# A change to a kernel

A Trainium2 kernel in Tile. Each change is traced through the code before it is run; then its result is given, and at the end why.

## The inputs

From the reference program:

~~~python
D_MODEL = 1024
BATCH = 1
SEQ = 256
DEPTH = 1
D_RNN = 1024
RNN_BLOCKS = 16
RNN_BW = D_RNN // RNN_BLOCKS
CONV_W = 4
LRU_C = 8.0
N_HEADS = 16
N_KV = 4
HEAD_DIM = 64
GROUP = N_HEADS // N_KV
WINDOW = 128
BLOCK_Q = 128
Q_DIM = N_HEADS * HEAD_DIM
KV_DIM = N_KV * HEAD_DIM
N_EXPERTS = 32
TOP_K = 4
D_FF = 1024
SWIGLU_LIMIT = 7.0
SWIGLU_ALPHA = 1.702
MOE_BLOCK = 128
EPS = 1e-6
SPLITS = (D_RNN, D_RNN, Q_DIM, KV_DIM, KV_DIM, D_MODEL, D_MODEL)
D_IN = sum(SPLITS)
kernel_name = "hybrid_rglru_swa_sink_moe_block"
_drawn_inputs = setup_inputs
def setup_inputs(seed: int = 0) -> dict:
    key = jax.random.key(seed)
    ks = jax.random.split(key, 24)
    f32 = jnp.float32
    L = DEPTH
    def nrm(k, shape, scale):
        return jax.random.normal(k, shape, f32) * scale
    def gain(k, shape):
        return 1.0 + 0.05 * jax.random.normal(k, shape, f32)
    u = jax.random.uniform(ks[12], (L, D_RNN), f32, 0.9, 0.999)
    sig = u ** (1.0 / LRU_C)
    rg_lambda = jnp.log(sig) - jnp.log1p(-sig)
    return {
        "x": nrm(ks[0], (BATCH, SEQ, D_MODEL), 1.0),
        "c": nrm(ks[1], (BATCH, D_MODEL), 1.0),
        "w_ada": nrm(ks[2], (L, D_MODEL, 6 * D_MODEL), 0.5 * D_MODEL ** -0.5),
        "b_ada": nrm(ks[3], (L, 6 * D_MODEL), 0.02),
        "norm_pre_mix": gain(ks[4], (L, D_MODEL)),
        "norm_post_mix": gain(ks[5], (L, D_MODEL)),
        "norm_pre_ffn": gain(ks[6], (L, D_MODEL)),
        "norm_post_ffn": gain(ks[7], (L, D_MODEL)),
        "w_in": nrm(ks[8], (L, D_MODEL, D_IN), D_MODEL ** -0.5),
        "b_in": nrm(ks[9], (L, D_IN), 0.02),
        "conv_w": nrm(ks[10], (L, CONV_W, D_RNN), CONV_W ** -0.5),
        "conv_b": nrm(ks[11], (L, D_RNN), 0.02),
        "rg_w_a": nrm(ks[13], (L, RNN_BLOCKS, RNN_BW, RNN_BW), RNN_BW ** -0.5),
        "rg_b_a": nrm(ks[14], (L, D_RNN), 0.02),
        "rg_w_x": nrm(ks[15], (L, RNN_BLOCKS, RNN_BW, RNN_BW), RNN_BW ** -0.5),
        "rg_b_x": nrm(ks[16], (L, D_RNN), 0.02),
        "rg_lambda": rg_lambda,
        "attn_sinks": nrm(ks[17], (L, N_HEADS), 0.5),
        "w_o_rnn": nrm(ks[18], (L, D_RNN, D_MODEL), D_RNN ** -0.5),
        "w_o_attn": nrm(ks[19], (L, Q_DIM, D_MODEL), Q_DIM ** -0.5),
        "w_out": nrm(ks[20], (L, D_MODEL, D_MODEL), D_MODEL ** -0.5),
        "router_w": nrm(ks[21], (L, D_MODEL, N_EXPERTS), D_MODEL ** -0.5),
        "router_b": nrm(ks[22], (L, N_EXPERTS), 0.01),
        "moe_w1": nrm(jax.random.fold_in(ks[23], 0), (L, N_EXPERTS, D_MODEL, 2 * D_FF), D_MODEL ** -0.5),
        "moe_b1": nrm(jax.random.fold_in(ks[23], 1), (L, N_EXPERTS, 2 * D_FF), 0.02),
        "moe_w2": nrm(jax.random.fold_in(ks[23], 2), (L, N_EXPERTS, D_FF, D_MODEL), D_FF ** -0.5),
        "moe_b2": nrm(jax.random.fold_in(ks[23], 3), (L, N_EXPERTS, D_MODEL), 0.02),
    }
def setup_inputs(seed=0):
    import zlib
    import numpy as np
    out = dict(_drawn_inputs(seed))
    spreads = {}
    factors = {'norm_post_ffn': 4.123,
     'rg_b_a': 8.0,
     'rg_b_x': 8.0,
     'attn_sinks': 4.331,
     'router_b': 3.359,
     'moe_b1': 8.0,
     'moe_b2': 8.0}
    for name, (base, spread) in spreads.items():
        noise = np.random.default_rng([zlib.crc32(name.encode()), seed]).standard_normal(out[name].shape)
        drawn = base * np.exp(spread * noise) if base else spread * noise
        out[name] = __import__('jax').numpy.asarray(drawn.astype(out[name].dtype))
    for name, factor in factors.items():
        out[name] = (out[name] * factor).astype(out[name].dtype)
    return out
~~~

## The kernel

This version passes the check below. Parts that the changes do not touch are left out, as marked.

~~~python
import math
from contextlib import ExitStack
import concourse.bass as bass
import concourse.tile as tile
from concourse import mybir
from concourse._compat import with_exitstack
F32 = mybir.dt.float32
F32R = mybir.dt.float32r
I32 = mybir.dt.int32
AF = mybir.ActivationFunctionType
OP = mybir.AluOpType
AX = mybir.AxisListType
ENG = mybir.EngineType
P = 128
D = 1024
S = 256
KC = D // P
NH = 16
E = 32
CAP = 64
ROUNDS = ((0, CAP), (64, 32), (96, 64), (160, 64), (224, 32))
# ... lines 22 to 28 stand in the diff
NEG = -1.0e30
PLAN = {0: ('', 'g0 s1'), 1: ('', 'h0 c1 s0 c0'), 2: ('A', 'g1 m1 A'), 3: ('R1 A M00 m0', 'h1 A R0 X00'), 4: ('d1 M01', 's3 X01'), 5: ('d0 M02', 'X02 E00 D0 A M10 A'), 6: ('', 'M11 N00 X10 M12'), 7: ('E01 s2 X11 N01', 'X12 T000 A'), 8: ('P00 T010', 'E10 c2 A T011'), 9: ('P01 m2', 'N10 c3 E11'), 10: ('', 'N11 D1 g3 q0 q1 S0 T100'), 11: ('P10 A T110', 'R2 T111 g2 m3'), 12: ('R3 P11', 'h2 A'), 13: ('S1', 'h3 d2 D2 d3 D3 A'), 14: ('', 'q2 S2 q3 y0 S3'), 15: ('A y2', ''), 16: ('y1', 'A'), 17: ('', 'A y3'), 19: ('', 'A A')}
ISSUE = {-1: 'wwaww', 0: 'aw', 2: 'w', 5: 'a', 8: 'aw', 11: 'w', 14: 'aa', 19: 'aw', 21: 'w', 22: 'aw', 28: 'w', 29: 'w', 31: 'w', 33: 'a', 36: 'aa', 37: 'aw', 42: 'w', 43: 'wawwa', 49: 'w', 50: 'w', 52: 'awa', 54: 'w', 60: 'w', 64: 'e', 69: 'ww', 71: 'e', 72: 'e', 74: 'e', 76: 'eee'}
BIG = 3.0e38
VEC = {}
_o = 0
for _n, _w in (("b_ada", 48), ("n_pre_mix", 8), ("n_post_mix", 8), ("n_pre_ffn", 8), ("n_post_ffn", 8),
               ("b_xr", 8), ("b_gr", 8), ("b_q", 8), ("b_k", 2), ("b_ga_r", 8), ("b_ga_a", 8),
               ("cw0", 8), ("cw1", 8), ("cw2", 8), ("cw3", 8), ("cb", 8), ("rba", 8), ("rbx", 8), ("lam", 8)):
    VEC[_n] = (_o, _w)
# ... lines 39 to 43 left out
def tile_hybrid_block(ctx: ExitStack, tc: tile.TileContext, x_in, c, vecs, rows, w_ada, w_g1, w_qk, w_v, w_gate,
                      w_bd, w_or, w_oa, w_o, w_router, w1, b1, w2, b2, out):
    nc = tc.nc
    consts = ctx.enter_context(tc.tile_pool(name="consts", bufs=1))
    big = ctx.enter_context(tc.tile_pool(name="big", bufs=1))
    ring = ctx.enter_context(tc.tile_pool(name="ring", bufs=RING))
    sm = ctx.enter_context(tc.tile_pool(name="sm", bufs=2))
    psum = ctx.enter_context(tc.tile_pool(name="psum", bufs=1, space=bass.MemoryType.PSUM))
    before_experts = ExitStack()
    tmp = before_experts.enter_context(tc.tile_pool(name="tmp", bufs=5))
    ctx.enter_context(tc.manual_schedule())
    def wtile(src, shape, queue=nc.sync):
        t = ring.tile([P] + list(shape), F32, name="w", tag="w")
        queue.dma_start(out=t, in_=src)
        return t
    def rtile(shape, name):
        return ring.tile([P] + list(shape), F32, name=name, tag="w")
    def t2(shape=(512,), parts=P, name="t2"):
        return tmp.tile([parts] + list(shape), F32, name=name, tag="t2")
    def bank(tag, shape=(512,), parts=P):
        return psum.tile([parts] + list(shape), F32, name="bank_" + tag, tag=tag, bufs={"p": 3, "a": 5}[tag])
    x = big.tile([P, 2, D], F32, name="x", tag="x")
    cs = rtile((2, D), "cs")
    cb, sc_ = cs[:, 0], cs[:, 1]
    nc.sync.dma_start(out=cb, in_=bass.AP(tensor=c.tensor, offset=c.offset, ap=[[0, P], [1, D]]))
    for t in range(2):
        nc.sync.dma_start(out=x[:, t], in_=x_in[:, t])
    wada = [ring.tile([P, 2, D], F32, name="w", tag="w")]
    for n in range(2):
        nc.sync.dma_start(out=wada[0][:, n], in_=w_ada[0, :, n])
    vec = tmp.tile([P, NVEC], F32, name="vec", bufs=1)
    nc.scalar.dma_start(out=vec, in_=vecs)
    def v(name, j=None):
        o, w = VEC[name]
        return vec[:, o:o + w] if j is None else vec[:, o + j:o + j + 1]
    small = consts.tile([P, 8], F32, name="small")
    eps, warm, ssq, nv, den_g = [small[:, i:j] for i, j in ((0, 1), (1, 2), (2, 4), (4, 6), (6, 8))]
    nc.vector.memset(eps, EPS)
    zero = t2((512,), name="zero")
    nc.vector.memset(zero, 0.0)
    b = bank("p")
    for _ in range(WARM):
        nc.tensor.matmul(b, zero[:, :P], zero, start=True, stop=True)
    diff = t2((P,), name="diff")
    nc.gpsimd.iota(diff, pattern=[[1, P]], base=0, channel_multiplier=-1, allow_small_or_imprecise_dtypes=True)
    ident = consts.tile([P, P], F32, name="ident")
    nc.vector.tensor_scalar(ident, diff, 0.0, None, op0=OP.is_equal)
    iota = consts.tile([P, S], F32, name="iota")
    nc.gpsimd.iota(iota, pattern=[[1, S]], base=0, channel_multiplier=0, allow_small_or_imprecise_dtypes=True)
    nd = t2((P + S,), name="nd")
    nd0, nd1 = nd[:, :P], nd[:, P:]
    nc.gpsimd.iota(nd0, pattern=[[1, P]], base=0, channel_multiplier=-1, allow_small_or_imprecise_dtypes=True)
    nc.gpsimd.affine_select(out=nd0, in_=nd0, pattern=[[-1, P]], compare_op=OP.is_ge, fill=NEG, base=0,
                            channel_multiplier=1)
    nc.gpsimd.iota(nd1, pattern=[[1, S]], base=-P, channel_multiplier=-1, allow_small_or_imprecise_dtypes=True)
    nc.gpsimd.affine_select(out=nd1, in_=nd1, pattern=[[-1, S]], compare_op=OP.is_ge, fill=NEG, base=P,
                            channel_multiplier=1)
    nc.gpsimd.affine_select(out=nd1, in_=nd1, pattern=[[1, S]], compare_op=OP.is_ge, fill=NEG, base=-1,
                            channel_multiplier=-1)
# ... lines 103 to 105 left out
    lt = consts.tile([P, 4, 8], F32, name="lt")
    ada = consts.tile([P, 48], F32, name="ada")
    junk = rtile((2, D), "junk")
    nc.scalar.activation(junk[:, 0], x[:, 0], AF.Square, accum_out=ssq[:, 0:1])
    nc.vector.scalar_tensor_tensor(junk[:, 1], x[:, 1], 1.0, x[:, 1], op0=OP.mult, op1=OP.mult,
                                   accum_out=ssq[:, 1:2])
    def ada_dot(wt, n, j):
        nc.vector.scalar_tensor_tensor(wt[:, n], wt[:, n], 1.0, sc_, op0=OP.mult, op1=OP.mult,
                                       accum_out=ada[:, j:j + 1])
    rt = sm.tile([P, 2], F32, name="rs")
    nc.scalar.activation(rt, ssq, AF.Sqrt, bias=eps, scale=1.0 / D)
    nc.vector.reciprocal(rt, rt)
    xn = rtile((2, D), "xn")
    nc.scalar.activation(xn[:, 0], x[:, 0], AF.Copy, scale=rt[:, 0:1])
    nc.vector.tensor_scalar(xn[:, 1], x[:, 1], rt[:, 1:2], None, op0=OP.mult)
    ada_dot(wada[0], 0, 0)
    xnT = rtile((KC, S), "xnT")
    for i in range(4):
        b = bank("a", (2, S))
        for n in range(2):
            for t in range(2):
                nc.tensor.transpose(b[:, n, t * P:(t + 1) * P], xn[:, t, (2 * i + n) * P:(2 * i + n + 1) * P], ident)
        nc.scalar.activation(xnT[:, 2 * i:2 * i + 2], b, AF.Copy)
# ... lines 129 to 131 left out
    scb = consts.tile([P, KC], F32, name="scb")
    ada_dot(wada[0], 1, 8)
    o_, _ = VEC["b_ada"]
    nc.vector.tensor_scalar(scb, vec[:, o_ + 8:o_ + 16], 1.0, None, op0=OP.add)
    hT = {}
    am = consts.tile([P, 2, KC], F32, name="am")
    xr = big.tile([P, KC, S + 3], F32, name="xr", tag="A")
    nc.vector.memset(xr[:, :, 0:3], 0.0)
    def split(w, pool=True, mid=lambda: None):
        hi, lo = [ring.tile([P, 2 * D], F32R, name=n_, tag="w") for n_ in ("hi", "lo")]
        parts = []
        for h in range(2):
            c_ = slice(h * D, (h + 1) * D)
            nc.scalar.activation(hi[:, c_], w[:, c_], AF.Copy)
            if h == 0:
                mid()
            (nc.gpsimd if h and pool else nc.vector).tensor_tensor(lo[:, c_], w[:, c_], hi[:, c_], op=OP.subtract)
            parts.append((hi[:, c_], lo[:, c_]))
        return parts
    THREE = ((0, 0), (0, 1), (1, 0))
    def mm3(o, w, z, start, stop, **kw):
        for i, (m, n) in enumerate(THREE):
            nc.tensor.matmul(o, w[m], z[n], start=start and i == 0, stop=stop and i == 2, **kw)
    hTh = big.tile([P, KC, S], F32R, name="hTh", tag="h")
    hTl = ring.tile([P, KC, S], F32R, name="hTl", tag="w")
    def split_h(k):
        nc.scalar.activation(hTh[:, k], hT[k], AF.Copy)
        nc.vector.tensor_tensor(hTl[:, k], hT[k], hTh[:, k], op=OP.subtract)
    def lru_scales():
        z, q, p = lt[:, 0], lt[:, 1], lt[:, 2]
        nc.vector.tensor_scalar(q, z, 2.0, None, op0=OP.add)
# ... lines 163 to 166 left out
        for n in (15, 13, 11, 9, 7, 5, 3):
            nc.vector.scalar_tensor_tensor(p, p, 1.0 / n, q, op0=OP.add, op1=OP.mult)
        nc.vector.scalar_tensor_tensor(p, p, 1.0, z, op0=OP.add, op1=OP.mult)
# ... lines 170 to 177 left out
    for k in range(KC):
# ... lines 179 to 194 left out
        if k < PLAIN:
            for f in range(16):
                nc.tensor.matmul(g1(f), wt[:, f * P:(f + 1) * P], hT[k], start=k == 0 and f % 2 == 0, stop=False,
                                 skip_group_check=True)
# ... lines 199 to 214 left out
    def mm_pair(w, z, mid, late=False):
        b = bank("p", (2, S))
        turns = [(n, i, k) for n in range(2) for i in range(3) for k in range(KC)]
        if late:
            turns.sort(key=lambda t: t[2])
        for j, (n, i, k) in enumerate(turns):
# ... lines 221 to 223 left out
            nc.tensor.matmul(b[:, n], w[n][m][:, k * P:(k + 1) * P], z[l][:, k],
                             start=k == 0 and i == 0 and (n == 0 or not late), stop=k == KC - 1 and i == 2,
                             skip_group_check=True)
# ... lines 227 to 284 left out
    def rnn_gates(u, bb):
        _, r_, i_, a_ = unit(u)
# ... lines 287 to 323 left out
    def y_parts(u):
        c_ = slice(2 * u, 2 * u + 2)
        y = gr[:, c_]
        if not yr:
            yr.extend(ring.tile([P, KC, S], F32R, name="yr", tag="w") for _ in range(2))
# ... lines 329 to 334 left out
    def att_mm(pr, st):
        blk, gs = STEPS[st]
        n = P * (blk + 1)
        bb = [bank("a", (len(gs), n)) for _ in range(2)]
# ... lines 339 to 368 left out
    def att_exp(pr, half):
        if half == 0:
            nc.scalar.activation(ess[pr], ess[pr], AF.Exp)
        for blk, gs in STEPS:
            t = att_tile(pr, half, blk, gs[0])
            for i, g in enumerate(gs):
                h = half * 4 + g
                nc.scalar.activation(t[:, i], t[:, i], AF.Exp, bias=nms[pr][:, blk, h:h + 1],
                                     accum_out=dens[pr][:, blk, h:h + 1])
    def att_norm(pr, half):
        den = dens[pr][:, :, half * 4:half * 4 + 4]
        nc.vector.tensor_tensor(den, den, ess[pr][:, :, half * 4:half * 4 + 4], op=OP.add)
        nc.vector.reciprocal(den, den)
        for blk, gs in STEPS:
            t = att_tile(pr, half, blk, gs[0])
            nc.gpsimd.tensor_tensor(t, t, den[:, blk, gs[0]:gs[0] + len(gs), None].to_broadcast(list(t.shape)),
                                    op=OP.mult)
    pTs = {}
    def att_turn(pr, blk, kbs):
        for kb in kbs:
            for half in range(2):
                b = bank("a", (4, P))
                for g in range(4):
                    t = att_tile(pr, half, blk, 0 if blk == 0 else g // 2 * 2)
                    gi = g if blk == 0 else g % 2
                    nc.tensor.transpose(b[:, g], t[:, gi, kb * P:(kb + 1) * P], ident)
                pT = pTs[kb, half] = t2((4, P))
                if half == 0:
                    nc.scalar.activation(pT, b, AF.Copy)
                else:
                    nc.vector.tensor_copy(pT, b)
    def att_apply(pr, blk):
        o = bank("a", (4, P))
# ... lines 402 to 406 left out
        if not ya:
            ya.append(big.tile([P, KC, S], F32R, name="ya", tag="q"))
            ya.append(ring.tile([P, KC, S], F32R, name="ya", tag="w"))
        hi, lo = [t[:, pr * 4:pr * 4 + 4, blk * P:(blk + 1) * P] for t in ya]
        nc.scalar.activation(hi, o, AF.Copy)
        nc.vector.tensor_tensor(lo, o, hi, op=OP.subtract)
# ... lines 413 to 415 left out
    order = [(E // 2 + i) % E for i in range(E)]
    w_in_, whl, w1_first = {}, {}, []
    rest = [*range(8, 12), *range(16, 20), *range(12, 16), *range(20, 24)]
    order_a = list(rest)
    assert "".join(ISSUE.values()).count("w") == NW and "".join(ISSUE.values()).count("a") == len(rest)
    def issue(point):
        for kind in ISSUE.get(point, ""):
            if kind == "e":
                w1_first.append(wtile(w1[order[0], len(w1_first)], (2 * D,)))
            elif kind == "a":
                m = order_a[len(late)]
                late[m] = wtile(w_ada[m], (2, D))
# ... lines 428 to 446 left out
    row = tmp.tile([P, NROW], F32, name="row", bufs=1)
    nc.sync.dma_start(out=cb, in_=w_bd)
    nc.sync.dma_start(out=row, in_=bass.AP(tensor=rows.tensor, offset=rows.offset, ap=[[0, P], [1, NROW]]))
    rw = tmp.tile([P, KC, E], F32, name="rw", bufs=1)
# ... lines 451 to 457 left out
    def run(tasks):
        for task in tasks.split():
            kind, n = task[0], [int(z) for z in task[1:]]
            if kind == "A":
                ada_run(rest.pop(0))
# ... lines 463 to 472 left out
            else:
                {"s": conv_start, "c": conv, "g": gelu, "h": gelu2, "d": decay, "D": decay2, "q": mult_sqrt, "S": scan,
                 "y": y_parts, "E": att_exp, "N": att_norm, "P": att_apply}[kind](*n)
    mgp = []
    def merge_a(i, b):
        c_ = slice(2 * i, 2 * i + 2)
        nc.vector.scalar_tensor_tensor(mg[:, c_], mgate[0][:, c_], 1.0, b, op0=OP.add, op1=OP.mult)
    def merge_r(i, b):
        if not mgp:
            mgp.extend(big.tile([P, KC, S], F32R, name="mgp", tag=tag) for tag in ("sgr", "gr"))
        c_ = slice(2 * i, 2 * i + 2)
        t = t2((2, S))
        nc.vector.scalar_tensor_tensor(t, mgate[1][:, c_], 1.0, b, op0=OP.add, op1=OP.mult)
        nc.vector.tensor_tensor(mg[:, c_], mg[:, c_], t, op=OP.add)
        nc.scalar.activation(mgp[0][:, c_], mg[:, c_], AF.Copy)
        nc.vector.tensor_tensor(mgp[1][:, c_], mg[:, c_], mgp[0][:, c_], op=OP.subtract)
# ... lines 489 to 491 left out
    for i in range(22):
        if i == 14:
            mg = big.tile([P, KC, S], F32, name="mg", tag="h")
        mid, after = PLAN.get(i, ("", ""))
        step(i, evac[i], lambda: run(mid))
        if i == 0:
            for f in range(8):
                b_ = g1b[4 + f // 2][:, (f % 2) * S:(f % 2 + 1) * S]
                nc.vector.tensor_scalar(gr[:, f], b_, v("b_gr", f), None, op0=OP.add)
        run(after)
    nc.vector.tensor_tensor(ada[:, 16:48], ada[:, 16:48], vec[:, o_ + 16:o_ + 48], op=OP.add)
    gm, a2, gf, sh2 = ada[:, 16:24], ada[:, 32:40], ada[:, 40:48], ada[:, 24:32]
    nc.vector.tensor_tensor(gm, gm, v("n_post_mix"), op=OP.mult)
    nc.vector.scalar_tensor_tensor(a2, a2, 1.0, v("n_pre_ffn"), op0=OP.add, op1=OP.mult)
    nc.vector.tensor_tensor(gf, gf, v("n_post_ffn"), op=OP.mult)
    def spread(dst, col):
        for i in range(2):
            b = bank("p")
            for n in range(4):
                k = 4 * i + n
                nc.tensor.transpose(b[:, n * P:(n + 1) * P], col[:, k:k + 1].to_broadcast([P, P]), ident)
            nc.scalar.activation(dst(i), b, AF.Copy)
    rws = big.tile([P, 2, D], F32, name="rws", tag="h")
# ... lines 515 to 528 stand in the diff
    top = consts.tile([P, 2, 8], F32, name="top")
    mk = consts.tile([P, 2, E + 4], F32, name="mk")
    gate = consts.tile([P, 2, E], F32, name="gate")
    gslot = consts.tile([P, 4], F32, name="gslot")
    mask = consts.tile([P, 2, E], F32, name="mask")
    pos = consts.tile([P, 2, E], F32, name="pos")
    sums = consts.tile([P, 2, 4], F32, name="sums")
    cnt = consts.tile([1, E], I32, name="cnt")
    mixb = {(t, h): bank("a") for t in range(2) for h in range(2)}
    def halves(h):
        return slice(h * 512, (h + 1) * 512)
    def w_out(t, ks):
        for h in range(2):
            for k in ks:
# ... lines 543 to 545 left out
    def square(src, t, i):
        j = t2()
        nc.scalar.activation(j, src, AF.Square, accum_out=sums[:, t, i:i + 1])
    def first_half(t, i, e=EPS):
        part = sm.tile([P, 1], F32, name="part")
        nc.vector.tensor_scalar(part, sums[:, t, i:i + 1], 1.0 / D, e, op0=OP.mult, op1=OP.add)
        return part
    def rstd2(t, i, part=None):
        part = first_half(t, i) if part is None else part
        r = sm.tile([P, 1], F32, name="rs2")
        nc.scalar.activation(r, sums[:, t, i + 1:i + 2], AF.Sqrt, bias=part, scale=1.0 / D)
        nc.vector.reciprocal(r, r)
        return r
    def residual(t, mid=lambda: None):
        m = [t2() for _ in range(2)]
# ... lines 561 to 567 left out
        for h in range(2):
            s = halves(h)
            nc.vector.scalar_tensor_tensor(x[:, t, s], m[h], r, x[:, t, s], op0=OP.mult, op1=OP.add)
            square(x[:, t, s], t, 2 + h)
        for h in range(2):
            s = halves(h)
            nc.vector.tensor_tensor(ht[:, t, s], x[:, t, s], rws[:, 1, s], op=OP.mult)
# ... lines 575 to 577 left out
    def norm2(t, part, mid=lambda: None):
        mid()
        r = rstd2(t, 2, part)
        nc.vector.tensor_scalar(ht[:, t, halves(0)], ht[:, t, halves(0)], r, None, op0=OP.mult)
        nc.scalar.activation(ht[:, t, halves(1)], ht[:, t, halves(1)], AF.Copy, scale=r)
    def turn_h2(t):
        for h in range(2):
            b = bank("p", (4, P))
            for n in range(4):
                nc.tensor.transpose(b[:, n], ht[:, t, (4 * h + n) * P:(4 * h + n + 1) * P], ident)
            if h == 0:
                nc.vector.tensor_copy(h2T[:, t, 0:4], b)
            else:
                nc.scalar.activation(h2T[:, t, 4:8], b, AF.Copy)
    def shifts():
        b = bank("p", (E,))
        for k in range(KC):
            nc.tensor.matmul(b, sh2[:, k:k + 1].to_broadcast([P, P]), rw[:, k], start=k == 0, stop=k == KC - 1)
        nc.vector.tensor_tensor(row[:, 272:304], row[:, 272:304], b, op=OP.add)
    def logits(t):
        lb = bank("p", (E,))
# ... lines 599 to 601 left out
    def choose(t, lb):
        nc.vector.tensor_tensor(lg[:, t, :E], lb, row[:, 272:304], op=OP.add)
        nc.vector.max(out=top[:, t], in_=lg[:, t, :E])
        nc.vector.memset(top[:, t, 4:8], -BIG)
        nc.vector.match_replace(out=mk[:, t], in_to_replace=top[:, t], in_values=lg[:, t], imm_value=BIG)
        nc.vector.tensor_scalar(mask[:, t], mk[:, t, :E], 1.0e38, None, op0=OP.is_ge)
    def number(t):
        pb = bank("p", (E,))
# ... lines 610 to 612 left out
        nc.vector.scalar_tensor_tensor(pos[:, t], pb, 1.0, mask[:, t], op0=OP.add, op1=OP.mult)
        nc.vector.tensor_scalar(pos[:, t], pos[:, t], -1.0, None, op0=OP.add)
    def weigh():
        nc.vector.tensor_scalar(nv, top[:, :, 0], -1.0, None, op0=OP.mult)
        for t in range(2):
            nc.scalar.activation(gate[:, t], lg[:, t, :E], AF.Exp, bias=nv[:, t:t + 1])
        for t in range(2):
            nc.vector.scalar_tensor_tensor(gate[:, t], gate[:, t], 1.0, mask[:, t], op0=OP.mult, op1=OP.mult,
                                           accum_out=den_g[:, t:t + 1])
        nc.vector.reciprocal(den_g, den_g)
# ... lines 623 to 634 stand in the diff
        xg, pms = xgs[b]
        if ps is None:
# ... lines 637 to 646 stand in the diff
                nc.scalar.activation(xg[:, f].rearrange("p e s -> p (e s)"), ps[:, n], AF.Identity, bias=sh2[:, f:f + 1])
        return ps
    for i in range(22, 26):
        step(i, None)
        if i < 24:
            for t in range(2):
                w_out(t, range(2 * i - 44, 2 * i - 42))
        if i == 22:
            shifts()
            spread(lambda i: rws[:, 0, halves(i)], gm)
# ... lines 657 to 659 left out
    def keep_warm(n):
        for _ in range(n):
            nc.tensor.matmul(warm_b, ident, rws[:, 0, halves(0)], start=True, stop=True)
    b0 = order[0] // 4
    pm0 = t2((2, 4, CAP))
# ... lines 665 to 669 left out
    warm_b = bank("a")
# ... lines 671 to 680 left out
    pss = [gather(b0, i, (0,), bank("a", (2, 4 * CAP))) for i in range(2)]
    choose(1, lb)
    number(1)
    pss += [gather(b0, i, (0,), bank("a", (2, 4 * CAP))) for i in range(2, 4)]
    slots(b0, 1, pm0[:, 1])
    xgs[b0] = (big.tile([P, KC, 4, CAP], F32, name="xg", tag="A" if b0 % 2 else "gr"), pm0)
    gather(b0, 0, (1,), pss[0])
    nb = bank("p", (E,), 1)
    for t in range(2):
        nc.tensor.matmul(nb, ones[:, 0:1], mask[:, t], start=t == 0, stop=t == 1)
    nc.vector.tensor_copy(cnt, nb)
    at_end = sorted(order[:AGAIN] + order[-2:])
    assert at_end == list(range(at_end[0], at_end[0] + AGAIN + 2))
    most = consts.tile([1, 1], I32, name="most")
# ... lines 695 to 732 stand in the diff
                    nc.tensor.matmul(o[q * w:(q + 1) * w, :n_], xk(k), w1t[k][:, c0:c0 + n_], start=k == 0,
                                     stop=k == KC - 1)
        return bb
    def swiglu(bb, r=0):
        n_ = shape(r)[3]
        g, l = [b[:, :n_] for b in bb]
        gl, s, li = t3("gl", (n_,)), t3("ys", (n_,)), t3("aT" if r else "li", (n_,))
        nc.vector.tensor_scalar(gl, g, LIMIT, None, op0=OP.min)
        nc.scalar.activation(s, gl, AF.Sigmoid, scale=ALPHA)
        nc.vector.tensor_scalar(li, l, LIMIT, -LIMIT, op0=OP.min, op1=OP.max)
        nc.vector.scalar_tensor_tensor(li, li, 1.0, gl, op0=OP.add, op1=OP.mult)
        nc.vector.tensor_tensor(li, li, s, op=OP.mult)
        return li
    def turned(li):
        n = li.shape[-1] // P
        ps = bank("p", (n, P))
        for j in range(n):
            nc.tensor.transpose(ps[:, j], li[:, j * P:(j + 1) * P], ident)
        return ps
    def turn(li, aT):
# ... lines 753 to 764 stand in the diff
        for t in range(2):
# ... lines 766 to 777 stand in the diff
        for k in ks:
            lhs = aT[:, k % j_, k // j_ * w:(k // j_ + 1) * w]
# ... lines 780 to 807 stand in the diff
                b = bank("p")
                nc.tensor.matmul(b, gT[:E, t * P:(t + 1) * P], b2s[h], start=True, stop=True)
                nc.scalar.activation(ff[:, t, halves(h)], b, AF.Copy)
    engines = [ENG.PE, ENG.Activation, ENG.DVE]
    def more(n, r, body):
        with tc.If(n > ROUNDS[r][0]):
            body(r)
            if r + 1 < len(ROUNDS):
                more(n, r + 1, body)
    def w1_load(e, spaces=()):
        ts = w1_first if e == order[0] else []
        for k in range(len(ts), KC):
            if k < KC - len(spaces):
                ts.append(wtile(w1[e, k], (2 * D,)))
            else:
                t = big.tile([P, 2 * D], F32, name="w", tag=spaces[k - KC])
                nc.sync.dma_start(out=t, in_=w1[e, k])
                ts.append(t)
        return ts
    def w2_load(e):
        ts = [wtile(w2[e, k], (2, D)) for k in range(3 if e == order[-1] else 4)]
        if e == order[-1]:
            ts.append(rtile((2, D), "w"))
            for i in range(2):
                nc.sync.dma_start(out=ts[3][:, i], in_=w2[e, 3, :, i])
        return ts
    def first_more(e, r, w1t):
# ... lines 835 to 841 stand in the diff
        combine(G, second(held[e % 2, r], w2t, G, y=shared[0] if shared else None, r=r), r)
    held, act, num, w1ts, w2ts, spare, shared = {}, {}, {}, {}, {}, [], []
    e = order[0]
    w1ts[e] = w1_load(e)
    bb = None
    xk = lambda e: lambda k: xgs[e // 4][0][:, k, e % 4]
    gather(b0, 1, (1,), pss[1])
    bb = first(e, xk(e), w1ts[e], range(0, 2))
    gather(b0, 2, (1,), pss[2])
    bb = first(e, xk(e), w1ts[e], range(2, 4), bb)
    gather(b0, 3, (1,), pss[3])
    bb = first(e, xk(e), w1ts[e], range(4, 8), bb)
    weigh()
    act[e] = swiglu(bb)
# ... lines 856 to 883 stand in the diff
            bias2(gT)
            halls = [big.tile([P, 4, P], F32, name="held", tag=tag) for tag in "kv"]
            hall = big.tile([P, 4, 4, P], F32, name="held", tag="sgr")
            halls += [hall[:, i] for i in range(4)]
# ... lines 888 to 905 stand in the diff
    with tc.If(some > CAP):
        spare[:] = [bank("a"), bank("a")]
# ... lines 908 to 913 stand in the diff
            again = nc.values_load(cnt[:, f:f + 1], engines=every, min_val=0, max_val=S,
                                   skip_runtime_bounds_check_because="a count of the tokens")
            with tc.If(again > CAP):
                for k in range(KC):
                    nc.scalar.dma_start(out=flat[k], in_=w1[f, k])
                first_more(f, 1, flat)
                more(again, 2, lambda r: first_more(f, r, flat))
                for k in range(4):
# ... lines 922 to 929 stand in the diff
    aT_e = t3("aT", (4, P))
    turn(act[e], aT_e)
    y = second(aT_p, w2ts[p_], Gs[0], range(2, 4), y)
    fb = {(t, h): bank("a") for t in range(2) for h in range(2)}
    for (t, h), b in fb.items():
        nc.tensor.matmul(b, ident, ff[:, t, halves(h)], start=True, stop=False, skip_group_check=True)
    def combine_last(G, ys, stop):
        for i, t, h in ((0, 0, 0), (0, 0, 1), (0, 1, 0), (1, 0, 0), (1, 0, 1), (0, 1, 1), (1, 1, 0), (1, 1, 1)):
            qs = slice(h * CAP, (h + 1) * CAP)
            nc.tensor.matmul(fb[t, h], G[0][qs, t * P:(t + 1) * P], ys[i][qs], start=False, stop=stop and i == 1,
                             skip_group_check=True)
    ys = second(aT_p, w2ts[p_], Gs[0], range(4, 8), y)
    y = second(aT_e, w2ts[e], Gs[1], range(0, 2), bank("p"))
    combine_last(Gs[0], ys, False)
    combine_last(Gs[1], second(aT_e, w2ts[e], Gs[1], range(2, 8), y), True)
    os, junk = [rtile((2, 2, 512), n_) for n_ in ("os", "junk")]
    def out_square(t, h):
        nc.scalar.activation(junk[:, t, h], fb[t, h], AF.Square, accum_out=sums[:, t, h:h + 1])
    def out_gain(t, h):
        nc.vector.tensor_tensor(os[:, t, h], fb[t, h], gfr[:, h], op=OP.mult)
    def out_add(t, h, r, vector=True):
        o = os[:, t, h]
        if vector:
            nc.vector.scalar_tensor_tensor(o, o, r, x[:, t, halves(h)], op0=OP.mult, op1=OP.add)
        else:
            nc.scalar.activation(o, o, AF.Copy, scale=r)
            nc.gpsimd.tensor_tensor(o, o, x[:, t, halves(h)], op=OP.add)
# ... lines 957 to 973 left out
def kernel(**inputs):
    import numpy as np
    import concourse.bacc as bacc
# ... lines 977 to 986 left out
    cut = np.cumsum([0, D, D, D, 256, 256, D, D])
# ... lines 988 to 990 left out
    def pairs(w):
        n = w.shape[1] // 256
        return w.reshape(KC, P, n, 2, P).transpose(2, 1, 3, 0, 4)
    ada_order = [j for k in range(8) for j in (k, 8 + k)] + list(range(16, 48))
    w_ada = a["w_ada"].T.reshape(48, P, D)[ada_order].reshape(24, 2, P, D).transpose(0, 2, 1, 3)
# ... lines 996 to 1000 left out
    bd = np.stack([a[n].reshape(KC, 2, 64, 64).transpose(1, 2, 0, 3).reshape(P, KC, 64)
                   for n in ("rg_w_a", "rg_w_x")], axis=1).reshape(P, D)
    apart = lambda z: np.concatenate([z[..., 0::2], z[..., 1::2]], axis=-1)
    arrays = {
        "x": a["x"].reshape(2, P, D).transpose(1, 0, 2),
# ... lines 1006 to 1011 left out
        "w_v": wi[4].reshape(KC, P, S).transpose(1, 0, 2),
        "w_gate": np.concatenate([pairs(wi[6]), pairs(wi[5])], axis=0),
        "w_bd": bd,
        "w_or": pairs(a["w_o_rnn"]),
        "w_oa": pairs(a["w_o_attn"][perm]),
        "w_o": a["w_out"].reshape(4, 2, P, D).transpose(0, 2, 1, 3).reshape(4, P, 2 * D),
        "w_router": a["router_w"].reshape(KC, P, E).transpose(1, 0, 2),
        "w1": apart(a["moe_w1"]).reshape(E, KC, P, 2 * D),
        "b1": apart(a["moe_b1"]).reshape(4 * E, 512),
        "w2": a["moe_w2"].reshape(E, 4, 2, P, D).transpose(0, 1, 3, 2, 4),
# ... lines 1022 to 1028 stand in the diff
        tile_hybrid_block(tc, *args)
    r = run_bass_kernel_spmd(nc, [arrays], core_ids=[0])
    return r.results[0]["out_0_dram"][None]
~~~

## The check

Each version is built for the chip and then run in the instruction-level simulator with its race detector on. The run must end, and the outputs must be finite and agree with the reference within bounds. A version can fail by a data race, a semaphore race, a deadlock, NaN or inf, wrong values, a read of memory that it has not written, or a refusal by the build. The simulator fills memory that was never written with NaN and refuses most reads of bytes that still belong to an earlier tile. Tile gives a tile its slot at its first write; tiles of one tag take their slots in the order in which the code first writes them, while other ready work may be reordered; a deadlock over slots is found when the kernel is built.

## Change 1, to the kernel above

~~~diff
--- before.py
+++ after.py
@@ -22,7 +22,7 @@
 EPS = 1e-6
 LIMIT = 7.0
 ALPHA = 1.702
-RING = 17
+RING = 18
 WARM = 5
 KW = (2, 2, 1)
 AGAIN = 6
@@ -515,14 +515,27 @@
     b2s = [big.tile([E, 512], F32, name="b2s", tag=tag) for tag in ("k", "v")]
     for i in range(2):
         nc.scalar.dma_start(out=b2s[i], in_=b2[:, i * 512:(i + 1) * 512])
-    b1s = consts.tile([P, 512], F32, name="b1s")
-    nc.scalar.dma_start(out=b1s, in_=b1)
+    b1t, b1r = [t2() for _ in range(2)], consts.tile([P, 2, 512], F32R, name="b1r")
+    for h in range(2):
+        for i in range(2):
+            nc.scalar.dma_start(out=b1t[h][64 * i:64 * i + 64], in_=b1[64 * h:64 * h + 64])
+    sel = consts.tile([P, 64], F32R, name="sel")
+    nc.vector.tensor_tensor(sel, ident[:, 0:64], ident[:, 64:128], op=OP.add)
+    sel2 = consts.tile([64, E], F32R, name="sel2")
+    nc.vector.tensor_tensor(sel2, ident[:64, 0:E], ident[:64, E:2 * E], op=OP.add)
+    slot = consts.tile([P, 2], F32, name="slot")
+    nc.gpsimd.iota(slot[:, 0:1], pattern=[[0, 1]], base=0, channel_multiplier=1, allow_small_or_imprecise_dtypes=True)
+    nc.vector.tensor_scalar(slot[:, 1:2], slot[:, 0:1], float(CAP), -float(CAP), op0=OP.is_ge, op1=OP.mult)
+    nc.vector.tensor_tensor(slot[:, 0:1], slot[:, 0:1], slot[:, 1:2], op=OP.add)
+    for h in range(2):
+        nc.scalar.activation(b1r[:, h], b1t[h], AF.Copy)
+        nc.vector.tensor_tensor(b1r[64:, h], b1t[h][64:], b1r[64:, h], op=OP.subtract)
     counts_ = t2((2, P), name="before")
     before, ones = counts_[:, 0], counts_[:, 1]
     nc.gpsimd.iota(before, pattern=[[1, P]], base=0, channel_multiplier=-1, allow_small_or_imprecise_dtypes=True)
     nc.vector.tensor_scalar(before, before, 0.0, None, op0=OP.is_gt)
     nc.vector.memset(ones, 1.0)
-    ht = big.tile([P, 2, D], F32, name="ht", tag="q")
+    ht = rtile((2, D), "ht")
     h2T = big.tile([P, 2, KC, P], F32, name="h2T", tag="A")
     lg = consts.tile([P, 2, E + 4], F32, name="lg")
     nc.gpsimd.memset(lg[:, :, E:], -BIG)
@@ -623,12 +636,20 @@
         for t in range(2):
             nc.vector.tensor_scalar(gate[:, t], gate[:, t], den_g[:, t:t + 1], None, op0=OP.mult)
     xgs = {}
+    hts = []
+    def split_tokens():
+        hth = big.tile([P, 2, D], F32R, name="hth", tag="q")
+        htl = ring.tile([P, 2, D], F32R, name="htl", tag="w")
+        for t in range(2):
+            nc.scalar.activation(hth[:, t], ht[:, t], AF.Copy)
+            nc.gpsimd.tensor_tensor(htl[:, t], ht[:, t], hth[:, t], op=OP.subtract)
+        hts.extend((hth, htl))
     def slots(b, t, out):
         nc.vector.tensor_tensor(out, iota[:, None, 0:CAP].to_broadcast([P, 4, CAP]),
                                 pos[:, t, 4 * b:4 * b + 4, None].to_broadcast([P, 4, CAP]), op=OP.is_equal)
     def gather(b, i, ts=range(2), ps=None):
         if b not in xgs:
-            pms = t3("pm", (2, 4, CAP))
+            pms = t3("pm", (2, 4, CAP), F32R)
             for t in range(2):
                 slots(b, t, pms[:, t])
             xgs[b] = (big.tile([P, KC, 4, CAP], F32, name="xg", tag="A" if b % 2 else "gr"), pms)
@@ -637,10 +658,12 @@
             ps = bank("p", (2, 4 * CAP))
         for n in range(2):
             f = 2 * i + n
+            parts = hts or [ht]
             for t in ts:
-                nc.tensor.matmul(ps[:, n], ht[:, t, f * P:(f + 1) * P], pms[:, t].rearrange("p a b -> p (a b)"),
-                                 start=t == 0 and n == 0 if len(ts) == 1 else t == 0, stop=t == 1,
-                                 skip_group_check=len(ts) == 1)
+                for j, z in enumerate(parts):
+                    nc.tensor.matmul(ps[:, n], z[:, t, f * P:(f + 1) * P], pms[:, t].rearrange("p a b -> p (a b)"),
+                                     start=t == 0 and n == 0 if len(ts) == 1 else t == 0 and j == 0,
+                                     stop=t == 1 and j == len(parts) - 1, skip_group_check=len(ts) == 1)
         if ts[-1] == 1:
             for n in range(2):
                 f = 2 * i + n
@@ -695,38 +718,45 @@
     nc.vector.tensor_reduce(most, cnt[:, at_end[0]:at_end[-1] + 1], axis=AX.X, op=OP.max)
     before_experts.close()
     tmp2 = ctx.enter_context(tc.tile_pool(name="tmp2", bufs=1))
-    def t3(tag, shape=(512,)):
-        return tmp2.tile([P] + list(shape), F32, name=tag, tag=tag, bufs=1)
+    def t3(tag, shape=(512,), dtype=F32):
+        return tmp2.tile([P] + list(shape), dtype, name=tag, tag=tag, bufs=1)
     def shape(r):
         s0, w = ROUNDS[r]
         return s0, w, P // w, D // (P // w)
     def gather1(e, r):
-        s0, w, q_, n_ = shape(r)
-        pms = t3("gl", (2, w))
+        s0, w = ROUNDS[r]
+        pms = t3("gl", (2, w), F32R)
         for t in range(2):
             nc.vector.tensor_scalar(pms[:, t], iota[:, s0:s0 + w], pos[:, t, e:e + 1], None, op0=OP.is_equal)
-        ps = bank("p", (n_,))
-        for t in range(2):
-            for q in range(q_):
-                nc.tensor.matmul(ps[q * w:(q + 1) * w], pms[:, t], ht[:, t, q * n_:(q + 1) * n_], start=t == 0, stop=t == 1)
-        xs = t3("ys", (n_,))
-        nc.scalar.activation(xs, ps, AF.Copy)
-        j_ = n_ // P
-        xg = t3("aT", (j_, q_, w))
-        nc.vector.tensor_tensor(xg, turned(xs).rearrange("p j (q s) -> p j q s", q=q_),
-                                sh2.rearrange("p (q j) -> p j q", q=q_)[:, :, :, None].to_broadcast([P, j_, q_, w]),
-                                op=OP.add)
+        ps = bank("p", (KC, w))
+        turns = [(f, t, z) for f in range(KC) for t in range(2) for z in hts]
+        for i, (f, t, z) in enumerate(turns):
+            nc.tensor.matmul(ps[:, f], z[:, t, f * P:(f + 1) * P], pms[:, t], start=i == 0, stop=i == len(turns) - 1,
+                             skip_group_check=True)
+        xg = t3("aT", (KC, w))
+        nc.vector.tensor_tensor(xg, ps, sh2[:, :, None].to_broadcast([P, KC, w]), op=OP.add)
         return xg
+    picks = {}
+    def pick(e):
+        picks[e] = tmp2.tile([P, 2, 2, CAP], F32R, name="pick", tag="pick", bufs=2)
+        nc.gpsimd.tensor_copy(picks[e].rearrange("p a b s -> p (a b) s"),
+                              sel[:, 4 * e % 64:4 * e % 64 + 4, None].to_broadcast([P, 4, CAP]))
     def first(e, xk, w1t, ks=range(KC), bb=None, r=0):
         _, w, q_, n_ = shape(r)
         bb = bb or (bank("a"), bank("a"))
+        if r == 0 and e not in picks:
+            pick(e)
         for k in ks:
             if k == KC - 1:
                 for i, o in enumerate(bb):
+                    c0, rows_ = (4 * e + 2 * i) % 64, b1r[:, e // 16]
+                    if r == 0:
+                        nc.tensor.matmul(o, picks[e][:, i].rearrange("p a b -> p (a b)"), rows_, start=False, stop=False)
+                        continue
                     for q in range(q_):
-                        c0 = 4 * e + 2 * i + q * n_ // 512
-                        nc.tensor.matmul(o[q * w:(q + 1) * w, :n_], ident[:, c0:c0 + 1].to_broadcast([P, w]),
-                                         b1s[:, q * n_ % 512:q * n_ % 512 + n_], start=False, stop=False)
+                        nc.tensor.matmul(o[q * w:(q + 1) * w, :n_],
+                                         sel[:, c0 + q * n_ // 512:c0 + q * n_ // 512 + 1].bitcast(F32).to_broadcast([P, w]),
+                                         rows_[:, q * n_ % 512:q * n_ % 512 + n_].bitcast(F32), start=False, stop=False)
             for i, o in enumerate(bb):
                 for q in range(q_):
                     c0 = i * D + q * n_
@@ -753,12 +783,12 @@
         nc.scalar.activation(aT, turned(li), AF.Copy)
     def marks(e, r):
         s0, w, q_, _ = shape(r)
-        pg = t3("gl" if r else "pg", (2, q_, w))
+        pg = t3("gl", (2, q_, w))
         for t in range(2):
             nc.vector.tensor_scalar(pg[:, t], iota[:, None, s0:s0 + w].to_broadcast([P, q_, w]), pos[:, t, e:e + 1], None,
                                     op0=OP.is_equal)
         return pg
-    def spots(e, pg, i=0, G=None):
+    def spots(e, pg, i=1, G=None):
         ps = bank("p", (S + 1,))
         for t in range(2):
             nc.tensor.transpose(ps[:, t * P:(t + 1) * P], pg[:, t].rearrange("p a b -> p (a b)"), ident)
@@ -766,12 +796,12 @@
             nc.tensor.matmul(ps[:, S:], pg[:, t].rearrange("p a b -> p (a b)"), gate[:, t, e:e + 1], start=t == 0,
                              stop=t == 1)
         if G is None:
-            G = tmp2.tile([P, S], F32R, name="G", tag=("G", "G1")[i], bufs=1)
+            G = tmp2.tile([P, S], F32R, name="G", tag="G1", bufs=1)
         g = gslot[:, i:i + 1]
         nc.scalar.activation(G, ps[:, :S], AF.Copy)
         nc.scalar.activation(g, ps[:, S:], AF.Copy)
         return G, g
-    def second(aT, w2t, G, ks=range(KC), y=None, r=0):
+    def second(aT, w2t, G, ks=range(KC), y=None, r=0, raw=False):
         _, w, q_, n_ = shape(r)
         y = y or bank("a")
         j_ = n_ // P
@@ -780,28 +810,49 @@
             for q in range(q_):
                 nc.tensor.matmul(y[q * w:(q + 1) * w, :n_], lhs, w2t[k // 2][:, k % 2, q * n_:(q + 1) * n_],
                                  start=k == 0, stop=k == KC - 1)
-        if ks[-1] < KC - 1:
-            return y
+        return y if ks[-1] < KC - 1 or raw else second_out(y, G, r)
+    def second_out(y, G, r=0):
+        n_ = shape(r)[3]
         hi, lo = [tmp2.tile([P, n_], F32R, name="ys", tag=tag, bufs=1) for tag in ("ys", "gl")]
         nc.scalar.activation(hi, y[:, :n_], AF.Copy, scale=G[1])
         nc.vector.scalar_tensor_tensor(lo, y[:, :n_], G[1], hi, op0=OP.mult, op1=OP.subtract)
         return hi, lo
-    def combine(G, ys, r=0):
+    def combine(G, ys, r=0, ts=range(2)):
         _, w, q_, n_ = shape(r)
-        for t in range(2):
-            for q in range(q_):
-                b, qs = bank("p", (n_,)), slice(q * w, (q + 1) * w)
+        for t in ts:
+            for q0 in range(0, q_, 2):
+                b = {q: bank("p", (n_,)) for q in (q0, q0 + 1)}
                 for i in (1, 0):
-                    nc.tensor.matmul(b, G[0][qs, t * P:(t + 1) * P], ys[i][qs], start=i == 1, stop=i == 0)
-                d = ff[:, t, q * n_:(q + 1) * n_]
-                nc.vector.tensor_tensor(d, d, b, op=OP.add)
-    def gates_turned():
-        ps = bank("p", (S,), E)
-        for t in range(2):
-            nc.tensor.transpose(ps[:, t * P:(t + 1) * P], gate[:, t], ident)
+                    for q in b:
+                        qs = slice(q * w, (q + 1) * w)
+                        nc.tensor.matmul(b[q], G[0][qs, t * P:(t + 1) * P], ys[i][qs], start=i == 1, stop=i == 0)
+                for q in b:
+                    d = ff[:, t, q * n_:(q + 1) * n_]
+                    nc.vector.tensor_tensor(d, d, b[q], op=OP.add)
+    bt = consts.tile([64, 2, S], F32R, name="bt")
+    def rows_turned():
+        ps = bank("p", (2, S), 64)
+        for i, z in enumerate((pos, gate)):
+            for t in range(2):
+                z2 = t3("gl", (2, E))
+                nc.vector.tensor_copy(z2, z[:, t, None, :].to_broadcast([P, 2, E]))
+                nc.tensor.transpose(ps[:, i, t * P:(t + 1) * P], z2.rearrange("p a b -> p (a b)"), ident)
         gT = t3("pm", (S,))
-        nc.vector.tensor_copy(gT[:E], ps)
+        nc.vector.tensor_copy(gT[:E], ps[:E, 1])
+        nc.scalar.activation(bt, ps, AF.Copy)
+        nc.vector.tensor_tensor(bt[E:, 1], ps[E:, 1], bt[E:, 1], op=OP.subtract)
+        nc.vector.tensor_scalar(bt[E:, 0], ps[E:, 0], 0.0, None, op0=OP.mult)
         return gT
+    def spots0(e, i=0, G=None):
+        ps = bank("p", (2, S))
+        nc.tensor.matmul(ps, sel2[:, e:e + 1].to_broadcast([64, P]), bt, start=True, stop=True)
+        if G is None:
+            G = tmp2.tile([P, S], F32R, name="G", tag="G", bufs=1)
+        g = gslot[:, i:i + 1]
+        nc.vector.tensor_scalar(G, ps[:, 0], slot[:, 0:1], None, op0=OP.is_equal)
+        nc.vector.scalar_tensor_tensor(t3("pg", (S,)), G, 1.0, ps[:, 1], op0=OP.mult, op1=OP.mult,
+                                       accum_out=g)
+        return G, g
     def bias2(gT):
         for t in range(2):
             for h in range(2):
@@ -835,7 +886,7 @@
         if r == 1 and not shared:
             spare[:] = [bank("a"), bank("a")]
         x1 = gather1(e, r)
-        first(e, lambda k: x1[:, k % x1.shape[1], k // x1.shape[1]], w1t, bb=spare, r=r)
+        first(e, lambda k: x1[:, k], w1t, bb=spare, r=r)
         turn(swiglu(spare, r), held[e % 2, r])
     def second_more(e, r, w2t):
         G = spots(e, marks(e, r), 1)
@@ -856,28 +907,35 @@
     def note(e):
         num[e] = nc.values_load(cnt[:, e:e + 1], engines=engines, min_val=0, max_val=S,
                                 skip_runtime_bounds_check_because="a count of the tokens")
+    rest = lambda: None
     for n in range(1, E - 1):
         p_, e = order[n - 1], order[n]
         if n == 1:
-            gT = gates_turned()
+            gT = rows_turned()
+            split_tokens()
         w1ts[e] = w1_load(e, ("sgr", "h", "A") if n == 1 else ())
         if n == E - 2:
-            bb = first(e, xk(e), w1ts[e], range(0, 4))
+            bb = first(e, xk(e), w1ts[e], range(0, 1))
+            rest()
+            bb = first(e, xk(e), w1ts[e], range(1, 4), bb)
             tail = rtile((2048,), "tail")
             gfr = tail[:, :D].rearrange("p (a b) -> p a b", a=2)
             spread(lambda i: gfr[:, i], gf)
             Gt = tmp2.tile([P, 2, S], F32R, name="G", tag="pm", bufs=1)
-            Gs = [spots(f, marks(f, 0), 2 + i, Gt[:, i]) for i, f in enumerate(order[-2:])]
+            Gs = [spots0(f, 2 + i, Gt[:, i]) for i, f in enumerate(order[-2:])]
             aT_p = tail[:, D:D + 512].rearrange("p (a b) -> p a b", a=4)
-        bb = first(e, xk(e), w1ts[e], range(4, 8), bb) if n == E - 2 else first(e, xk(e), w1ts[e])
+            bb = first(e, xk(e), w1ts[e], range(4, 8), bb)
+        else:
+            bb = first(e, xk(e), w1ts[e], range(0, 1))
+            rest()
+            bb = first(e, xk(e), w1ts[e], range(1, 8), bb)
         if n >= AGAIN:
             note(e)
             more(num[e], 1, lambda r: first_more(e, r, w1ts[e]))
         w2ts[p_] = w2_load(p_)
-        pg = marks(p_, 0)
         aT = t3("aT", (4, P))
         turn(act[p_], aT)
-        G = spots(p_, pg)
+        G = spots0(p_)
         act[e] = swiglu(bb)
         if n == 1:
             ff = big.tile([P, 2, D], F32, name="ff", tag="h")
@@ -888,18 +946,22 @@
             for i in range(2):
                 held.update({(i, 2): halls[i], (i, 3): halls[2 + i], (i, 1): halls[4 + i][:, 0:2],
                              (i, 4): halls[4 + i][:, 2:4]})
+        y = second(aT, w2ts[p_], G, raw=True)
         if n > AGAIN:
             more(num[p_], 1, lambda r: second_more(p_, r, w2ts[p_]))
-        ys = second(aT, w2ts[p_], G)
+        ys = second_out(y, G)
         if n < E - 4:
             for i in (0, 1) if n == 1 else (n % 4,):
                 gather(order[n - n % 4 + 4] // 4, i)
         if n == E - 2:
             turn(act[e], aT_p)
-        combine(G, ys)
+        combine(G, ys, ts=(0,))
+        rest = lambda G=G, ys=ys: combine(G, ys, ts=(1,))
     p_, e = order[-2:]
     w1ts[e], w2ts[p_], w2ts[e] = w1_load(e), w2_load(p_), w2_load(e)
-    bb = first(e, xk(e), w1ts[e])
+    bb = first(e, xk(e), w1ts[e], range(0, 1))
+    rest()
+    bb = first(e, xk(e), w1ts[e], range(1, 8), bb)
     every = engines + [ENG.SP]
     some = nc.values_load(most, engines=every, min_val=0, max_val=S,
                           skip_runtime_bounds_check_because="a count of the tokens")
@@ -908,6 +970,8 @@
         shared.append(bank("a"))
         note(e)
         more(num[e], 1, lambda r: first_more(e, r, w1ts[e]))
+        more(num[p_], 1, lambda r: second_more(p_, r, w2ts[p_]))
+        more(num[e], 1, lambda r: second_more(e, r, w2ts[e]))
         flat = w1ts[e]
         wt = [w.rearrange("p (a b) -> p a b", a=2) for w in flat[:4]]
         for f in order[:AGAIN]:
@@ -922,8 +986,6 @@
                     nc.scalar.dma_start(out=wt[k], in_=w2[f, k])
                 second_more(f, 1, wt)
                 more(again, 2, lambda r: second_more(f, r, wt))
-        more(num[p_], 1, lambda r: second_more(p_, r, w2ts[p_]))
-        more(num[e], 1, lambda r: second_more(e, r, w2ts[e]))
     act[e] = swiglu(bb)
     nc.scalar.activation(warm, eps, AF.Sqrt)
     y = second(aT_p, w2ts[p_], Gs[0], range(0, 2), bank("p"))
@@ -1022,7 +1084,7 @@
         "b2": a["moe_b2"],
     }
     arrays = {f"in_{k}_dram": np.ascontiguousarray(z) for k, z in arrays.items()}
-    nc = bacc.Bacc("TRN2", target_bir_lowering=False, num_devices=1)
+    nc = bacc.Bacc("TRN2", target_bir_lowering=False, num_devices=1, dynamic_dma_scratch_size=2048)
     args = [nc.dram_tensor(k, z.shape, F32, kind="ExternalInput").ap() for k, z in arrays.items()]
     args.append(nc.dram_tensor("out_0_dram", (S, D), F32, kind="ExternalOutput").ap())
     with tile.TileContext(nc) as tc:
~~~

### Trace

1. The diff in order.
- `RING` 17 to 18: one more 8 KiB slot of tag "w".
- `b1s` becomes `b1t` (two t2 tiles) and `b1r`; new `sel`, `sel2`, `slot`; `ht` moves from big tag "q" to the ring.
- `split_tokens` makes `hth` (tag "q") and `htl` (ring); `pm` becomes F32R; `gather` loops over parts.
- `gather1` writes one bank `(KC, w)`; `pick` tiles carry the bias; `first` reads `b1r`.
- `spots` defaults to slot 1 and tag "G1"; `second` gains `raw` and `second_out`; `combine` takes `ts` and holds two "p" banks.
- `rows_turned`, `bt` and `spots0` replace the transposed marks.
- The main loop defers half of `combine` through `rest`, and computes `y` before the second `more`.
- Two `more` calls move ahead of the `again` loop; the DMA scratch becomes 2048.

2. Does SBUF still fit? Growth: ring 8192, `b1r` over `b1s` 2048, `sel` 256, `sel2` 128, `slot` 8, `bt` 2048, `pick` 2 x 1024. The sum is 14728 bytes. The scratch argument gives back 16384 - 2048 = 14336, as the Trainium skill reckons a 16 KiB descriptor carveout in each partition. Net growth is 392 bytes.
Visible total: ring 18 x 8192 = 147456. Big: x, h, q, sgr, gr at 8192, A at 8288, k and v at 2048, together 53344. Visible consts about 10.1 KB. tmp2: pm, gl, ys, aT, li, pick at 2048 and pg, G, G1 at 1024, together 15360. That is near 226300 of 229376 - 2048 = 227328. About 1 KB remains before hidden or rounded small tiles. The printed lines show no overflow; this stays a residual risk. The printed DMAs are on sync and scalar, so no visible DMA needs the Pool ring.

3. Bias rows. `b1` is (128, 512). `b1t[h]` holds rows 64h..64h+63 twice, in partitions 0-63 and 64-127. The Copy fills all of `b1r[:, h]`; the subtract then replaces `b1r[64:, h]` by the remainder, all operands starting at partition 64. `sel` column c has ones at rows c and c+64, so a product gives hi + lo. For e = 16, i = 0: c0 = 64 % 64 = 0 and half 16 // 16 = 1. For e = 15, i = 1: c0 = 62, half 0; q = 1 takes column 63. `pick` copies four columns, and `[:, i]` gives 2 x 64 = 128 stationary columns in q order. Rounds use `c0 + q * n_ // 512`: with w = 32 that is 0, 0, 1, 1. Indices agree.

4. Are `pick` bytes ready and kept? `pick(e)` is written on GpSimd, SBUF to SBUF, at the first `first` call for e, after tmp2 opens; it is read at k = 7. Two buffers cover alternate experts. Ready.

5. Does `gather` mix dtypes? The b0 gathers run before `split_tokens`, with `hts` empty, so F32 `ht` meets F32 `pm0`. From n = 1, F32R parts meet F32R `pms`. The last index, n = 27, asks for order[28] // 4 = 3, never b0 = 4 again. In each n of these later gathers the first matmul has start at t == 0, j == 0 and the last has stop at t == 1, j == 1.

6. `gather1`: 8 x 64 x 4 = 2048 bytes, one bank. Only i == 0 has start. By the Trainium skill that clears the bits of the whole bank over the written quadrants, so each later f first overwrites, then adds. All writes cover 128 partitions. `x1[:, k]` is [128, w], matching the new lambda, and `sh2[:, f]` is the same shift the main gather adds.

7. `spots0`. `rows_turned` duplicates pos and gate to 64 columns and transposes into `ps[64, 2, 256]`, one bank. `bt` gets rounded values; rows 32-63 become the gate remainder and zero for pos. `sel2` adds rows e and e+32, so pos comes as itself + 0, and gate as hi + lo. pos is an integer from -1 to 255. `slot` is p for p < 64 and p - 64 above. `G` is then one where pos equals the slot, and -1 never matches. The accumulator sums G times gate over 256 tokens, the same quantity `gate` matmuls gave. One PSUM input each time; the partition-32 operands all start at 32. `rows_turned` runs after `weigh()`, so gate is final. `gT` still reads `ps[:E, 1]`, gate itself.

8. Does the deferred `combine` lose `ys`, "gl" or "G"? Between `combine(ts=(0,))` and `rest()` stand only loads and `first(..., range(0, 1))`, which writes "pick" and "a" banks. `first_more` (writes "gl", "ys", "aT") and the new `spots0` come after `rest()`. The lambda binds G and ys by default arguments. After n = 30 the last `rest()` precedes the final If. At n = 1 it is a no-op.

9. Can `y` held across `more` exhaust the five "a" banks? At that point `swiglu(bb)` has read bb and `turn(swiglu(spare...))` has read spare. Held: `y`. `second_more` takes one bank for each of rounds 1..4: four. Even four taken in turn beside `y` make five. In the final If: bb 2, spare 2, shared 1 make five, and `second_more` reuses `shared[0]`. `combine` holds two of three "p" banks, q and q+1, each read before the pair repeats. The two row groups write different banks, so no collision.

10. Ring at the tail: w1 8, w2 of `p_` 4, w2 of `e` 4, `tail` 1, `htl` 1 = 18 = `RING`. Earlier occupants (w1 of n = 30, w2 of n = 29) are last read before these loads. At n = 1, `ht` is last read by `split_tokens`. `hth` follows `ya` in "q", which the old `ht` also followed. Slots come from a free pool, so a long-lived `htl` blocks only its own.

11. Moved `more` calls. Now `second_more(p_)` and `second_more(e)` read `held` before the `again` loop calls `first_more(f)`, which writes the same `held[f % 2, r]`. The `again` loop overwrites only `w1ts[e]`, whose readers `first` and `first_more(e)` come before. `w2ts` and `aT_p` stay intact for the closing products. The order is safe.

12. Precision: hi and lo of tokens, bias and gates are both carried, so F32R rounding leaves only second-order error; marks are exact.

13. No fault follows from the printed lines. The riskiest new access is the deferred read of `ys` and `G`, closed by `rest()` standing before `first_more` and `spots0`. The thin SBUF margin is the main doubt, with slot deadlock behind it. The forecast is a pass.

Verdict before the run: it passes the check (chance of passing: 77 in 100).

### Result

The version passed the check. It also gave the right result on a Trainium2 chip.

## Why change 1 passed

A near version deadlocked:

~~~text
DeadlockException: Deadlock detected!
Tile pick_3185 (needed by I-3186, InstTensorCopy from kernel.py::748) is waiting for a slot of tag 'pick' (without tag= or offset=, a tile's tag is its name) of pool 'tmp2' (bufs=2); all of that tag's slots are held by pick_2929, pick_3031.
Tile w_3429 (needed by I-3430, InstDMACopy from kernel.py::57) is waiting for a slot of tag 'w' (without tag= or offset=, a tile's tag is its name) of pool 'ring' (bufs=18); all of that tag's slots are held by htl_3008, w_3181, w_3229, w_3231, w_3233, w_3235, w_3298, w_3300, w_3302, w_3304, w_3306, w_3308, w_3310, w_3312, w_3360, w_3362, w_3364, w_3366.
[cut]
~~~

From that version to this one (the hunks that bear on the fault; 4 others are left out):

~~~diff
--- before.py
+++ after.py
@@ -751,5 +745,5 @@
         _, w, q_, n_ = shape(r)
         bb = bb or (bank("a"), bank("a"))
-        if e not in picks:
+        if r == 0 and e not in picks:
             pick(e)
         for k in ks:
@@ -757,11 +751,11 @@
                 for i, o in enumerate(bb):
                     c0, rows_ = (4 * e + 2 * i) % 64, b1r[:, e // 16]
-                    if w == CAP:
+                    if r == 0:
                         nc.tensor.matmul(o, picks[e][:, i].rearrange("p a b -> p (a b)"), rows_, start=False, stop=False)
                         continue
                     for q in range(q_):
                         nc.tensor.matmul(o[q * w:(q + 1) * w, :n_],
-                                         sel[:, c0 + q // 2:c0 + q // 2 + 1].bitcast(F32).to_broadcast([P, w]),
-                                         rows_[:, q % 2 * n_:q % 2 * n_ + n_].bitcast(F32), start=False, stop=False)
+                                         sel[:, c0 + q * n_ // 512:c0 + q * n_ // 512 + 1].bitcast(F32).to_broadcast([P, w]),
+                                         rows_[:, q * n_ % 512:q * n_ % 512 + n_].bitcast(F32), start=False, stop=False)
             for i, o in enumerate(bb):
                 for q in range(q_):
~~~

The place where the version could most easily have broken is the `pick` tile. `tmp2` gives tag "pick" `bufs=2`, while 32 experts each get one. The `again` loop runs after all of them and, through `first_more`, calls `first` again in rounds 1 to 4 for the first six experts.

Here `if r == 0:` keeps every read of `picks[e]` in that expert's own first pass. All later rounds take the bias columns from `sel`, a tile of `consts`. A pick is therefore last read before the next but one needs its slot.

The near version tested `if w == CAP:`. `ROUNDS` has width 64 at indices 0, 2 and 3, so `more(again, 2, ...)` read `picks[f]` of the first experts near the end of the program. A tile keeps its slot until its last reader, so the first two picks held both slots, and the third pick had to come earlier than those readers.

The message shows this: `pick_3185` waits on `pick_2929` and `pick_3031`, likely the first two experts' picks. The ring wait of `w_3429` likely follows, since weights behind the blocked bias product stay unread. The holding of slots comes from the message, the late readers from the code.

The changed guard on `pick(e)` goes with it, though every expert already has a pick by then.

The trace in hindsight. The trace reached a pass without closing the real risk. Step 4 says of the pick "Two buffers cover alternate experts", which holds here, but it never asks whether the `again` loop reads an old pick; `if r == 0:` is the line it needed. Step 13 names the deferred `combine` as the riskiest access instead.

False, step 11: "The again loop overwrites only `w1ts[e]`". That loop also writes `held[f % 2, r]`, as the same step says, besides `ff` and the t3 tiles. Only its weight DMAs are confined to `w1ts[e]`.

The pass settles the SBUF margin of step 2 and the slot doubt of step 13. Step 2 rested partly on unseen tiles. Whether any round past the first was taken at run time is not printed.

To carry over. When a per-expert tile with few slots replaces a constant operand, list its readers in late repeat passes as well as in the main loop, and check whether the condition that selects it (here a width shared by rounds 0, 2 and 3) lets a late pass read an early tile.
